# A change to a kernel

A Trainium2 kernel in Tile. Each change is traced through the code before it is run; then its result is given, and at the end why.

## The inputs

From the reference program:

~~~python
D_MODEL = 1024
BATCH = 1
SEQ = 512
DEPTH = 2
POOL_GROUPS = 4
POOL_WINDOWS = (2, 4, 8, 16)
POOL_WIDTH = 3 * D_MODEL // 8
POOL_GROUP_DIM = POOL_WIDTH // POOL_GROUPS
CONV_WIDTH = 3 * D_MODEL // 8
HEAD_DIM = 64
DIL_CONFIGS = ((128, 1), (512, 4), (2048, 16))
HEADS_PER_GROUP = 4
ATTN_HEADS = HEADS_PER_GROUP * len(DIL_CONFIGS)
ATTN_WIDTH = ATTN_HEADS * HEAD_DIM
ATTN_OUT_WIDTH = HEADS_PER_GROUP * HEAD_DIM
ROT_DIM = HEAD_DIM // 4
ROPE_THETA = 500000.0
QUERY_BLOCK = 128
N_BRANCHES = 3
IN_SPLITS = (POOL_WIDTH, CONV_WIDTH, CONV_WIDTH, CONV_WIDTH, ATTN_WIDTH, ATTN_WIDTH, ATTN_WIDTH, N_BRANCHES * D_MODEL)
IN_WIDTH = POOL_WIDTH + 3 * CONV_WIDTH + 3 * ATTN_WIDTH + N_BRANCHES * D_MODEL
MEM_LEN = 256
MEM_HEADS = 4
MEM_HEAD_DIM = D_MODEL // 8
MEM_WIDTH = MEM_HEADS * MEM_HEAD_DIM
D_FF = ((8 * D_MODEL // 3 + 127) // 128) * 128
CONV_K = 3
RMS_EPS = 1e-6
GRID_W = 64
CTX_LEN = 256
ROPE_THETA_2 = 10000.0
ROPE_FREQS = HEAD_DIM // 4
A_HEADS = 8
def setup_inputs(seed=0):
    out = dict(first_inputs(seed))
    for name, value in second_inputs(seed + 1).items():
        if name != "x":
            out[name + "_2"] = value
    return out
def setup_inputs(seed=0):
    import zlib
    import numpy as np
    out = dict(_drawn_inputs(seed))
    spreads = {}
    factors = {'b_mod_2': 2.853,
     'norm_g_2': 4.641,
     'qk_norm_a_2': 8.0,
     'diff_lambda_2': 5.485,
     'diff_subln_2': 8.0,
     'sink_c_2': 8.0,
     'rpb_d_2': 8.0}
    for name, (base, spread) in spreads.items():
        noise = np.random.default_rng([zlib.crc32(name.encode()), seed]).standard_normal(out[name].shape)
        drawn = base * np.exp(spread * noise) if base else spread * noise
        out[name] = __import__('jax').numpy.asarray(drawn.astype(out[name].dtype))
    for name, factor in factors.items():
        out[name] = (out[name] * factor).astype(out[name].dtype)
    return out
~~~

## The kernel

This version passes the check below. Parts that the changes do not touch are left out, as marked.

~~~python
import math
from contextlib import ExitStack
import numpy as np
import concourse.bass as bass
import concourse.tile as tile
from concourse import mybir
from concourse.masks import make_identity
F32 = mybir.dt.float32
F32R = mybir.dt.float32r
BF16 = mybir.dt.bfloat16
I32 = mybir.dt.int32
AF = mybir.ActivationFunctionType
ALU = mybir.AluOpType
AX = mybir.AxisListType.X
PSUM = bass.MemoryType.PSUM
DRAM = bass.MemoryType.DRAM
P = 128
D = 1024
T = 512
NB = T // P
KD = D // P
EPS = 1e-6
NEG = -1e30
POOLW = 384
GATE0 = 4 * 384 + 3 * 768
MEM = 256
# ... lines 27 to 33 stand in the diff
    return ap.rearrange("p (i r) -> p r i", r=NB)
def block_view(ap):
    return ap.rearrange("p (r i) -> p r i", r=NB)
def blk(b):
    return slice(b * P, (b + 1) * P)
def drain(gen):
    for _ in gen:
        pass
class Act(list):
    ready = None
    def at(self, k, b):
        return tuple(z[:, blk(b)] for z in self[k])
    def block(self, b):
        if self.ready is not None:
            self.ready(b)
def chain(*gens):
    for g in gens:
        yield from g
def mix(main, fills, ahead=0.0):
    fills = list(fills)
    b = 0.0
    while b < ahead:
        b += next(fills[0][0], ahead)
    a = b = 0.0
    for c in main:
        a += c
        while fills and b < fills[0][1] * a:
            d = next(fills[0][0], None)
            if d is None:
                fills.pop(0)
# ... lines 64 to 66 left out
class Core:
    def __init__(self, nc, tc, es, I):
        self.nc, self.tc, self.I = nc, tc, I
        pool = lambda name, **kw: es.enter_context(tc.tile_pool(name=name, bufs=1, **kw))
        self.cp = pool("const")
        self.wp = pool("wstream")
        self.ap = pool("acts")
        self.sp = pool("small")
# ... lines 75 to 81 left out
        self.zero = self.cp.tile([P, 1], F32, name="zero")
        nc.vector.memset(self.zero, 0.0)
        self.evac = 0
        self.bg = None
# ... lines 86 to 91 left out
    def pe(self, us):
# ... lines 93 to 97 left out
        if self.bg is not None and self.clk >= self.next_tick and not self.hold_bg:
            self.next_tick = self.clk + CONFIG["tick"] / 10
            with self.tc.high_priority(offset=-CONFIG["bg"]):
                next(self.bg, None)
    def defer(self, us, key, fn):
        self.later.append((self.clk + us, key, fn))
    def need(self, key):
        while True:
            z = next((z for z in self.later if z[1][:len(key)] == key), None)
# ... lines 107 to 111 left out
        a = Act((hl[0][:, k], hl[1][:, k]) for k in range(KD))
        a.ready = lambda b: self.need((hl[2], b))
        return a
    def key(self, name):
        self.n_key += 1
        return f"{name}{self.n_key}"
    def ps1(self, n=512):
        return self.pp.tile([P, n], F32, tag="mm", name="mm", bufs=CONFIG["mm"])
    def ps2(self):
        return self.pp.tile([P, 1024], F32, tag="wide", name="wide", bufs=CONFIG["wide"])
    def t4(self, n=1024, dt=F32):
        return self.ap.tile([P, n], dt, tag="t4", name="t4", bufs=CONFIG["t4"])
    def a4(self, shape, dt=F32):
        return self.ap.tile([P] + list(shape), dt, tag="a4", name="a4", bufs=CONFIG["a4"])
    def pair(self, n=T):
        t = self.a4([2, n], F32R)
        return t[:, 0], t[:, 1]
    def hT(self):
        h = self.ap.tile([P, KD, T], F32R, tag="hTh", name="hTh", bufs=1)
        l = self.ap.tile([P, KD, T], F32R, tag="hTl", name="hTl", bufs=1)
        return h, l, self.key("h")
    def cT(self):
        a = self.ap.tile([P, 2, KD, CTX], F32R, tag="acc", name="acc", bufs=1)
        return a[:, 0], a[:, 1], self.key("c")
# ... lines 136 to 142 stand in the diff
    def row(self, src):
        t = self.a4([src.shape[-1]])
        self.nc.sync.dma_start(out=t, in_=src.to_broadcast([P, src.shape[-1]]))
        return t
    def load(self, src):
        t = self.a4([D])
        self.nc.sync.dma_start(out=t, in_=src)
        return t
    def w(self, *args):
        with self.tc.high_priority(offset=CONFIG["wp"]):
            return self.w_piece(*args)
    def w_piece(self, src, k0, nk, c0, ncol, pairs=False):
        nc = self.nc
        raw = self.wp.tile([P, nk, ncol], F32, tag="wraw", name="wraw", bufs=CONFIG["raw"])
        if pairs and k0 < 4:
            for e in range(2):
                r0 = 256 * e + 64 * k0
                nc.sync.dma_start(out=raw[64 * e:64 * e + 64],
                                  in_=src[r0:r0 + 64 * nk, c0:c0 + ncol].rearrange("(k p) n -> p k n", p=64))
        else:
            nc.sync.dma_start(
                out=raw, in_=src[k0 * P:(k0 + nk) * P, c0:c0 + ncol].rearrange("(k p) n -> p k n", p=P)
            )
        h = self.wp.tile([P, nk, ncol], F32R, tag="wh", name="wh", bufs=CONFIG["w"])
        nc.scalar.copy(h, raw)
        l = self.wp.tile([P, nk, ncol], F32R, tag="wl", name="wl", bufs=CONFIG["w"])
        nc.vector.tensor_sub(l, raw, as32(h))
        return h, l
    def mm3(self, out, L, R, first, last):
        mm = self.nc.tensor.matmul
        mm(out, L[0], R[0], start=first, stop=False)
        mm(out, L[0], R[1], start=False, stop=False)
        mm(out, L[1], R[0], start=False, stop=last)
    def split(self, h, l, src, scale=1.0):
        nc = self.nc
        if scale == 1.0:
            nc.scalar.copy(h, src)
            nc.vector.tensor_sub(l, src, as32(h))
        else:
            nc.scalar.activation(h, src, AF.Copy, scale=scale)
            nc.vector.scalar_tensor_tensor(l, src, scale, as32(h), op0=ALU.mult, op1=ALU.subtract)
    def rstd(self, parts):
        nc = self.nc
        n = parts[0].shape[-1]
        v = self.sm(n)
        if len(parts) == 2:
            nc.vector.tensor_scalar(v, parts[0], parts[1], EPS, op0=ALU.add, op1=ALU.add)
        else:
            nc.vector.tensor_scalar(v, parts[0], EPS, None, op0=ALU.add)
        r = self.sm(n)
        nc.gpsimd.tensor_tensor(r, v, self.mhalf.to_broadcast([P, n]) if n > 1 else self.mhalf, op=ALU.pow)
        return r
    def sq(self, src, n=D):
        ss = self.sm()
        self.nc.scalar.activation(self.junk[:, :src.shape[-1]], src, AF.Square, scale=n ** -0.5, accum_out=ss)
        return ss
    def prenorm(self, x, g, hT, b, d, shift=None):
# ... lines 200 to 203 left out
        for s in cs:
            nc.vector.scalar_tensor_tensor(xs[:, s], x[:, s], r, g[:, s], op0=ALU.mult, op1=ALU.mult)
# ... lines 206 to 208 left out
        def later():
            pt = self.ps2()
            pv = pt.rearrange("p (k t) -> p k t", k=KD)
            for k in range(KD):
                nc.tensor.transpose(pt[:, blk(k)], xs[:, blk(k)], self.ident)
            for i in range(2):
                o = [z[i] if isinstance(z, list) else z[:, 4 * i:4 * i + 4] for z in hT[:2]]
                self.split(o[0][:, :, blk(b)], o[1][:, :, blk(b)], pv[:, 4 * i:4 * i + 4])
        self.defer(CONFIG["d_" + d] / 10, (hT[2], b), later)
# ... lines 218 to 221 left out
    def postnorm(self, x, parts):
        r = self.rstd([p[1] for p in parts])
        for i, (y, _) in enumerate(parts):
            z = x[:, i * 512:(i + 1) * 512]
            self.nc.vector.scalar_tensor_tensor(z, y, r, z, op0=ALU.mult, op1=ALU.add)
    def postnorm2(self, x, ys, g):
        t = self.t4()
        cs = (slice(0, 512), slice(512, 1024))
        self.postnorm(x, [self.gained(y, g[:, s], t[:, s]) for y, s in zip(ys, cs)])
    def fm(self, src, col, act, n=T):
        w = self.w(src, 0, KD, col, P)
        ps = self.ps1(n)
        self.fm_into(ps, w, act, 0, n)
        return ps
    def fm_into(self, ps, w, act, a, b):
        for t in range(a // P, (b + P - 1) // P):
            act.block(t)
        for k in range(KD):
            self.mm3(ps[:, a:b], (w[0][:, k], w[1][:, k]), (act[k][0][:, a:b], act[k][1][:, a:b]), k == 0, k == KD - 1)
            if (k + 1) % CONFIG["sf"] == 0:
                self.pe((b - a) * 3 * CONFIG["sf"] / 2370)
# ... lines 243 to 245 left out
    def halves(self, ws, act):
        pss = [self.ps1() for _ in ws]
        self.hold = True
        for a, b in ((0, 256), (256, 512)):
            for w, ps in zip(ws, pss):
# ... lines 251 to 253 left out
    def tm_into(self, ps, ws, act, b):
# ... lines 255 to 257 left out
        for k in range(nk):
            wh, wl = ws[k // kpp]
            self.mm3(ps, act.at(k, b), (wh[:, k % kpp], wl[:, k % kpp]), k == 0, k == nk - 1)
            if (k + 1) % CONFIG["st"] == 0 or k == nk - 1:
                self.pe(ps.shape[-1] * 3 * (k % CONFIG["st"] + 1) / 2370)
# ... lines 263 to 265 left out
    def tm(self, src, c0, n, acts, evac, between=None, ws=None):
        ws = ws or self.tm_w(src, KD, c0, n)
        for i, (act, blocks, base) in enumerate(acts):
# ... lines 269 to 272 left out
            for b in range(blocks):
                ps = self.ps1(n)
# ... lines 275 to 277 left out
    def softmax2(self, p, S, nmx, den, n):
        nc = self.nc
        v3 = lambda z: z.rearrange("p (b k) -> p b k", b=2)
        nc.vector.tensor_reduce(nmx, v3(S[:, :2 * n]), axis=AX, op=ALU.max, negate=True)
        for i in range(2):
            z = slice(i * n, (i + 1) * n)
            nc.scalar.activation(p[:, z], S[:, z], AF.Exp, bias=nmx[:, i:i + 1], scale=1.0, accum_out=den[:, i:i + 1])
        nc.vector.reciprocal(den, den)
        nc.vector.tensor_mul(v3(p), v3(p), den.rearrange("p (b o) -> p b o", o=1).to_broadcast([P, 2, n]))
    def pair_scores(self, S, segs):
        for c0, n, q, k in segs:
            for i, j in ((0, 0), (0, 1), (1, 0)):
                for e in range(2):
                    z = slice(64 * e, 64 * e + 64)
                    self.nc.tensor.matmul(S[e][:, c0:c0 + n], q[i][z], k[j][z], start=i == 0 and j == 0, stop=i == 1)
    def neg_min(self, out, S, add, acc, start=3e38):
        self.nc.vector.tensor_tensor_reduce(out=out, in0=S, in1=add, scale=-1.0, scalar=start, op0=ALU.add, op1=ALU.min, accum_out=acc)
# ... lines 295 to 299 left out
    def exp2(self, p, nmx, extra=None):
        nc = self.nc
        den = self.sm(2)
# ... lines 303 to 315 left out
    def keys_T(self, ps, n):
        nc = self.nc
        todo = [p[:, blk(m)] for p in ps for m in range(n)]
        out, held = [], []
        for a in range(0, len(todo), 8):
            part = todo[a:a + 8]
            pT = self.t4(len(part) * P)
            held.append(pT)
            for b in range(0, len(part), 4):
                z = part[b:b + 4]
                pt = self.ps1(len(z) * P)
                for i, t in enumerate(z):
                    nc.tensor.transpose(pt[:, blk(i)], t, self.ident)
                o = pT[:, b * P:(b + len(z)) * P]
                if (self.evac >> ((a + b) // 4)) & 1:
                    nc.vector.tensor_copy(o, pt)
                else:
                    nc.scalar.copy(o, pt)
            out += [pT[:, blk(i)] for i in range(len(part))]
        return [out[i * n:(i + 1) * n] for i in range(len(ps))], held
# ... lines 336 to 349 left out
    def pipe(self, units, lag=1, order=0):
# ... lines 351 to 355 left out
        def behind(n):
# ... lines 357 to 359 left out
            if wait and len(wait) >= n:
                _, _, _, t, v = wait.pop(0)
# ... lines 362 to 366 left out
        for u in units:
# ... lines 368 to 378 left out
            wait.append(u)
# ... lines 380 to 397 left out
    ], axis=1)
# ... lines 399 to 415 left out
    for _ in range(n):
# ... lines 417 to 422 left out
def rope1_tables(core, pos, inv):
# ... lines 424 to 435 left out
    parts = iter(range(4))
# ... lines 437 to 448 left out
    for rep in range(2):
# ... lines 450 to 455 left out
        terms = sorted(
            [(c * u, t, c) for t, u in ((hi, 2.0 ** 20), (mid, 2.0 ** 10), (q, 1.0)) for c in C],
            key=lambda z: -z[0],
        )
        for _, t, c in terms:
# ... lines 461 to 470 left out
class Block1:
# ... lines 472 to 474 left out
        nc, I, cp = self.c.nc, self.c.I, self.c.cp
# ... lines 476 to 610 left out
    def attend(self):
# ... lines 612 to 616 left out
        units = []
        po, qs = {}, {}
        order = [(hp, r) for hp in range(2) for r in range(NB)]
        def prep(i):
            if i < len(order):
                hp, r = order[i]
                t = c.t4(768, F32R).rearrange("p (z g t) -> p z g t", z=2, g=3)
                c.split(t[:, 0], t[:, 1], q[r].rearrange("p (g h) t -> p h g t", h=2)[:, hp])
                qs[i] = t
        for i, (hp, r) in enumerate(order):
            st = {}
            def s(i=i, hp=hp, r=r, st=st):
                if i == 0:
                    prep(0)
                t = qs.pop(i)
                S = [c.ps2(), c.ps2()]
                segs = []
                for g in range(3):
                    k = kT[hp][g] if g == 0 else tuple(z[:, blk(r)] for z in kT[hp][g])
                    segs.append(((0, 512, 640)[g], (512, 128, 128)[g], (t[:, 0, g], t[:, 1, g]), k))
                c.pair_scores(S, segs)
                p = [c.t4(768), c.t4(768)]
                mx = c.sm(2)
                for e in range(2):
                    c.neg_min(p[e], S[e][:, :768], self.mask[:, r], mx[:, e:e + 1])
                st["m"] = c.exp2(p, mx)
                st["p"] = p
                prep(i + 1)
            def t(st=st):
                st["pT"], _ = c.keys_T(st["p"], 6)
# ... lines 647 to 677 left out
        c, nc, I = self.c, self.c.nc, self.c.I
# ... lines 679 to 697 left out
        for q, ps in zip(self.mq, c.fm_halves(c.I["w_mq"][l], [j * P for j in range(4)], act)):
            nc.scalar.activation(q, ps, AF.Copy, scale=128 ** -0.5)
    def mem_attend(self, done):
# ... lines 701 to 704 left out
        units = []
        po = {}
        for r in range(NB):
            for j in (0, 2):
                st = {}
                def s(r=r, j=j, st=st):
                    S = c.ps2()
                    p, nmx, den = c.t4(2 * MEM), c.sm(2), c.sm(2)
                    for i in range(2):
                        nc.tensor.matmul(S[:, i * MEM:(i + 1) * MEM], self.mq[j + i][:, blk(r)], kT[:, j + i], start=True, stop=True)
                    c.softmax2(p, S, nmx, den, MEM)
                    st["p"] = p
                def t(st=st):
                    (st["pT"],), _ = c.keys_T([st["p"]], 4)
# ... lines 719 to 756 left out
    def ffn(self, l, act, gpost, finish, early):
# ... lines 758 to 798 left out
        def emit_down(ci):
            ks = chunks[ci]
# ... lines 801 to 832 left out
    def run(self, finish_last, early_last):
        c, nc, I = self.c, self.c.nc, self.c.I
        src = [I["x"].rearrange("(i r) d -> i r d", r=NB)[:, r] for r in range(NB)]
        hT = c.hT()
        with c.tc.high_priority(offset=1000):
# ... lines 838 to 846 left out
        for l in range(2):
# ... lines 848 to 892 left out
            done = []
# ... lines 894 to 924 left out
        self.blocks = blocks
# ... lines 926 to 930 left out
        self.blocks = blocks
# ... lines 932 to 937 left out
CTX = 256
NCB = CTX // P
HALF = slice(0, 64), slice(64, 128)
KEYS = T + CTX
# ... lines 942 to 969 left out
class Mod:
    def __init__(self, core):
        self.c = core
    done = 0
# ... lines 974 to 977 left out
        c, nc, I = self.c, self.c.nc, self.c.I
# ... lines 979 to 983 left out
        self.raw = c.dram([2, 2, 6 * D])
# ... lines 985 to 1031 left out
        ps = c.ps1()
        for i, (acc, _) in enumerate(rows):
# ... lines 1034 to 1036 left out
        for i, (_, dst) in enumerate(rows):
# ... lines 1038 to 1062 left out
class Block2:
    def __init__(self, core, mod):
        self.c, self.m = core, mod
    def consts(self):
        c, nc, I = self.c, self.c.nc, self.c.I
# ... lines 1068 to 1094 left out
        sm = c.sm(2)
        nc.vector.tensor_reduce(sm, pr, axis=AX, op=ALU.add)
        nc.scalar.activation(sm, sm, AF.Exp)
        lam0 = 0.8 - 0.6
        self.nlam = take(1)
# ... lines 1100 to 1120 left out
        nc.scalar.activation(qe(sq), eq, AF.Square, scale=0.125)
# ... lines 1122 to 1126 left out
        nc.vector.tensor_reduce(ss, v3(sq), axis=AX, op=ALU.add)
# ... lines 1128 to 1144 left out
    def to_T(self, t, dsts, scale, key):
# ... lines 1146 to 1157 left out
        c.defer(CONFIG["d_head"] / 10, (key,), later)
    def q_dst(self, dst, b):
        if b < NB:
            return [(0, 2, dst[0][0][:, :, blk(b)]), (2, 4, dst[0][1][:, :, blk(b)])]
        return [(0, 4, dst[1][:, :, blk(b - NB)])]
    def proj_a(self, l, xa, ca, ctx_q):
# ... lines 1164 to 1168 left out
        Q = [c.a4([2, T]) for _ in range(2)], (c.a4([4, CTX]) if ctx_q else None)
        def ev_q(b, ps):
# ... lines 1171 to 1174 left out
            nc.scalar.copy(t.rearrange("p (q e d) -> p e q d", e=2, d=64),
# ... lines 1176 to 1179 left out
        xs, cs = (xa, NB, 0), (ca, NCB, NB)
        yield from c.tm(src, 0, 512, [cs, xs] if ctx_q else [xs], ev_q)
        k = c.a4([KEYS], F32R), c.a4([KEYS], F32R)
        v = c.a4([NB + NCB, P])
        def k_out(b):
            return lambda pv: c.split(k[0][:, blk(b)], k[1][:, blk(b)], pv[:, 0])
        def ev_kv(b, ps):
            nc.scalar.copy(v[:, b], ps[:, 128:256])
# ... lines 1188 to 1191 left out
            nc.scalar.copy(t, ps[:, :128])
# ... lines 1193 to 1195 left out
        yield from c.tm(src, 512, 256, [xs, cs], ev_kv)
        self.A = Q, k, v
    def proj_b(self, xa, ca):
        c, nc = self.c, self.c.nc
        src = c.I["w_in2"][0]
        xs, cs = (xa, NB, 0), (ca, NCB, NB)
        qb = [c.a4([2, T]) for _ in range(2)], c.a4([4, CTX])
        def ev(b, ps, dsts, scale):
            t = c.t4(512)
            nc.scalar.copy(t, ps)
            if b < NB:
                self.rope(t, 8, b)
            self.to_T(t, dsts, scale, "B")
        yield from c.tm(src, 768, 512, [xs, cs], lambda b, ps: ev(b, ps, self.q_dst(qb, b), 0.125))
        kx, kc = [c.a4([2, T]) for _ in range(2)], c.a4([4, CTX])
        yield from c.tm(src, 1280, 512, [xs, cs], lambda b, ps: ev(
            b, ps, [(0, 2, kx[0][:, :, blk(b)]), (2, 4, kx[1][:, :, blk(b)])] if b < NB else [(0, 4, kc[:, :, blk(b - NB)])], 1.0))
        vb = [c.a4([2, 512]) for _ in range(3)]
        yield from c.tm(src, 1792, 512, [xs, cs], lambda b, ps: nc.scalar.copy(vb[b // 2][:, b % 2], ps))
        c.need(("B",))
        K = [c.ap.tile([P, 4, KEYS], F32R, tag=z, name=z, bufs=1) for z in ("hTh", "hTl")]
        for i in range(2):
            c.split(K[0][:, 2 * i:2 * i + 2, :T], K[1][:, 2 * i:2 * i + 2, :T], kx[i])
        c.split(K[0][:, :, T:], K[1][:, :, T:], kc)
        self.B = qb, K, vb
    def proj_d(self, xa, ca):
        c, nc = self.c, self.c.nc
        src = c.I["w_in2"][1]
        vd = [c.a4([2, 512]) for _ in range(3)]
        yield from c.tm(src, 1792, 512, [(xa, NB, 0), (ca, NCB, NB)], lambda b, ps: nc.scalar.copy(vd[b // 2][:, b % 2], ps))
        q2 = [c.a4([2, T]) for _ in range(2)]
        for m in range(4):
            ps = c.fm(src, 768 + m * P, xa)
            nc.scalar.activation(q2[m // 2][:, m % 2], ps, AF.Copy, scale=0.125)
            yield 5.2
        kx = [c.pair() for _ in range(4)]
        kc = [c.a4([4, CTX], F32R) for _ in range(2)]
        kd = [(kx[m], (kc[0][:, m], kc[1][:, m])) for m in range(4)]
        ws = []
        for i, (act, n) in enumerate(((xa, T), (ca, CTX))):
            for m in range(4):
                if i == 0:
                    ws.append(c.w(src, 0, KD, 1280 + m * P, P))
                ps = c.ps1(n)
# ... lines 1240 to 1245 left out
    def ktiles(self, b):
        return list(range(NB + NCB)) if b < NB else list(range(NB, NB + NCB))
    def gqa_units(self, outs, cost, soft, vrange, avail):
# ... lines 1249 to 1251 left out
        units, qs = [], {}
        def prep(kt):
            if kt < 4:
                qs[kt] = c.split_t4([Q[0][kt // 2][:, kt % 2]], T)
        for kt in range(4):
            po = {}
            for b in range(NB):
                st = {}
                def s(kt=kt, b=b, st=st):
                    if kt == 0 and b == 0:
                        prep(0)
                    *st["p"], st["m"] = soft(kt, b, [c.ps2(), c.ps2()], [z[:, blk(b)] for z in qs[kt]], k)
                    if b == 1:
                        prep(kt + 1)
                def t(st=st):
                    p, n = st["p"]
                    st["pT"], st["t"] = c.keys_T(p, n)
                def v(kt=kt, b=b, po=po, st=st):
                    if b == 0:
                        po["t"] = c.ps1()
                    c.pv(po["t"][:, blk(b)], st["pT"], [[va[:, m, HALF[e]] for m in vrange(b)] for e in range(2)])
                    if b == NB - 1:
                        f = outs(kt)
                        c.split(f[0], f[1], po["t"])
                        if kt == 3:
                            avail.append("first")
                units.append((cost, s, lambda st=st: st["m"](), t, v))
        return units
    def attend_a(self, outs, avail):
        c, nc = self.c, self.c.nc
        def soft(kt, b, S, q, k):
            c.pair_scores(S, [(0, T, q, [z[:, :T] for z in k]), (T, CTX, q, [z[:, T:] for z in k])])
            p = [c.t4(KEYS), c.t4(KEYS)]
            return p, KEYS // P, c.exp2(p, c.out_neg(p, S, KEYS))
        return self.gqa_units(outs, 4.0, soft, self.ktiles, avail)
    def attend_actx(self, outs):
        c, nc = self.c, self.c.nc
        Q, k, va = self.A
        units = []
        for kt in range(4):
            st = {}
            def s(kt=kt, st=st):
                q = c.split_t4([Q[1][:, kt]], CTX)
                S = [c.ps2(), c.ps2()]
                c.pair_scores(S, [(i * CTX, CTX, [z[:, blk(i)] for z in q], [z[:, T:] for z in k]) for i in range(NCB)])
                st["p"] = [c.t4(2 * CTX), c.t4(2 * CTX)]
                for e in range(2):
                    c.softmax2(st["p"][e], S[e], c.sm(2), c.sm(2), CTX)
            def t(st=st):
                st["pT"], _ = c.keys_T(st["p"], 4)
            def v(kt=kt, st=st):
                po = c.ps1(CTX)
                vs = [[va[:, NB + m, HALF[e]] for m in range(NCB)] for e in range(2)]
                for i in range(NCB):
                    c.pv(po[:, blk(i)], [z[2 * i:2 * i + 2] for z in st["pT"]], vs)
# ... lines 1307 to 1372 stand in the diff
        def scale():
            nc.vector.tensor_mul(rd, rd, r)
            for h in range(4):
                nc.vector.scalar_tensor_tensor(t[:, blk(h)], po[:, blk(h)], rd[:, h:h + 1], self.subln,
                                               op0=ALU.mult, op1=ALU.mult)
            c.defer(CONFIG["d_sub"] / 10, (key, i), later)
        def later():
            pt = c.ps1()
            for h in range(4):
                nc.tensor.transpose(pt[:, blk(h)], t[:, blk(h)], c.ident)
            c.split(*outs(i), pt.rearrange("p (h t) -> p h t", h=4))
            if done is not None:
                done.append(b)
        c.defer(CONFIG["d_ss"] / 10, (key, i), scale)
    def attend_c(self, outs, avail):
        c, nc = self.c, self.c.nc
        def rng(b):
            return max(b - 1, 0), min(b + 2, NB)
        def soft(kt, b, S, q, k):
            lo, hi = rng(b)
            nl = hi - lo
            n = (nl + 2) * P
            mo = {0: P, NB - 1: 5 * P}.get(b, 0)
            c.pair_scores(S, [(T - nl * P, nl * P, q, [z[:, lo * P:hi * P] for z in k]), (T, CTX, q, [z[:, T:] for z in k])])
            p = [c.t4(n), c.t4(n)]
            mx = c.sm(2)
            sk = [self.nsink[:, kt + 4 * e:kt + 4 * e + 1] for e in range(2)]
            for e in range(2):
                c.neg_min(p[e], S[e][:, T - nl * P:KEYS], self.band[:, mo:mo + n], mx[:, e:e + 1], sk[e])
            return p, nl + 2, c.exp2(p, mx, sk)
        return self.gqa_units(outs, 3.2, soft, lambda b: list(range(*rng(b))) + [NB, NB + 1], avail)
    def load_bias(self):
        c, nc = self.c, self.c.nc
        self.U = []
        for tag in ("hTh", "hTl"):
            u = c.ap.tile([P, 4, 14, 64], F32, tag=tag, name=tag, bufs=1)
            for i in range(4):
                nc.sync.dma_start(out=u[:, i], in_=c.I["rpb"][len(self.U)])
                self.U.append(u[:, i])
    def attend_d(self, outs, done):
        c, nc = self.c, self.c.nc
        qd, kd, vd = self.B
        units, qs = [], {}
        def prep(b):
            if b < NB:
                qs[b] = [z.rearrange("p (k t) -> p k t", k=4) for z in c.split_t4([z[:, :, blk(b)] for z in qd], 4 * P)]
        for b in range(NB):
            po = {}
            for kt in range(4):
                st = {}
                def s(kt=kt, b=b, st=st):
                    if kt == 0 and b == 0:
                        prep(0)
                    S = [c.ps2(), c.ps2()]
                    q = [z[:, kt] for z in qs[b]]
                    c.pair_scores(S, [(0, T, q, kd[kt][0]), (T, CTX, q, kd[kt][1])])
                    p = [c.t4(KEYS), c.t4(KEYS)]
                    m1, mx = c.sm(2), c.sm(2)
                    for e in range(2):
                        c.neg_min(p[e][:, :512], S[e][:, :512],
                                  self.U[2 * kt + e][:, 6 - 2 * b:14 - 2 * b].rearrange("p s k -> p (s k)"), m1[:, e:e + 1])
                        c.neg_min(p[e][:, 512:], S[e][:, 512:768], self.band[:, 3 * P:5 * P], mx[:, e:e + 1], m1[:, e:e + 1])
                    st["m"] = c.exp2(p, mx)
                    st["p"] = p
                    if kt == 2:
                        prep(b + 1)
                def t(st=st):
                    st["pT"], _ = c.keys_T(st["p"], 6)
                def v(kt=kt, b=b, po=po, st=st):
                    if kt == 0:
                        po["t"] = c.ps1()
                    vs = [[vd[m // 2][:, m % 2, (2 * kt + i) * 64:(2 * kt + i) * 64 + 64] for m in range(6)] for i in range(2)]
                    c.pv(po["t"][:, blk(kt)], st["pT"], vs)
                    if kt == 3:
                        pv = po["t"].rearrange("p (k t) -> p k t", k=4)
                        c.split(outs[0][:, :, blk(b)], outs[1][:, :, blk(b)], pv)
                        done.append(b)
                units.append((4.0, s, lambda st=st: st["m"](), t, v))
        return units
    def out_first(self, l, out, y0, s0, avail):
        c, nc = self.c, self.c.nc
        w = c.I["w_out2"][l]
        so = CONFIG["so"]
        while "first" not in avail:
            yield 0.2
        ws = c.tm_w(w, KD, 0, 512, True)
        oX, _ = out()
        def part(ps, act, i, ks):
            for z in ks:
                c.mm3(ps, act.at(z, i), (ws[z // 2][0][:, z % 2], ws[z // 2][1][:, z % 2]), z == ks[0], z == ks[-1])
                if (z + 1) % so == 0:
                    c.pe(so * 0.65)
                    if z < ks[-1]:
                        yield so * 0.65
        for b in range(NB):
            if b % 2 == 0:
                y2 = c.a4([D]) if l else c.t4()
            y0[b] = y2[:, (b % 2) * 512:(b % 2) * 512 + 512]
            ps = c.ps1()
            yield from part(ps, oX, b, range(KD // 2))
            nc.scalar.copy(y0[b], ps)
            yield so * 0.65
        while 0 not in avail:
            yield 0.2
        oT, oC = out()
        order = list(range(NB))
        if oC:
            order[NB - 1:NB - 1] = range(NB, NB + NCB)
        for b in order:
            while min(b, NB) not in avail and NB not in avail:
                yield 0.2
            act, i = (oT, b) if b < NB else (oC, b - NB)
            act.block(i)
            ps = c.ps1()
            if b < NB:
                yield from part(ps, act, i, range(KD // 2, KD))
                nc.vector.tensor_add(y0[b], y0[b], ps)
            else:
                if i == 0:
                    y2 = c.a4([D])
                y0[b] = y2[:, i * 512:i * 512 + 512]
                yield from part(ps, act, i, range(KD))
                nc.scalar.copy(y0[b], ps)
            s0[b] = c.sq(y0[b])
            yield so * 0.65
    def out_proj(self, l, oT, oC, csrc, cdst, y0, s0):
        c, nc = self.c, self.c.nc
        w = c.I["w_out2"][l]
        acts = [(oT, NB, 0)] + ([(oC, NCB, NB)] if oC else [])
        def parts(b, ps, g):
# ... lines 1503 to 1505 left out
        st = {"x": [self.m.row(l, 0, i) for i in (2, 3, 4)]}
        def between():
            st["c"] = [self.m.row(l, 1, i) for i in (2, 3, 4)]
            st["cT"] = [c.a4([KD // 2, CTX], F32R) for _ in range(4)]
            st["key"] = c.key("c")
        def ev(b, ps):
            if b < NB:
                g = st["x"]
                c.postnorm(self.x[b], parts(b, ps, g[0]))
# ... lines 1515 to 1517 left out
            x = c.load(csrc[blk(b - NB)])
            y1 = c.t4(512)
            nc.scalar.copy(y1, ps)
            s1 = c.sq(y1)
            def later():
                nc.vector.tensor_mul(y0[b], y0[b], g[0][:, :512])
                nc.vector.tensor_mul(y1, y1, g[0][:, 512:])
                c.postnorm(x, [(y0[b], s0[b]), (y1, s1)])
                nc.sync.dma_start(out=cdst[blk(b - NB)], in_=x)
                c.prenorm(x, g[1], (t[0:2], t[2:4], st["key"]), b - NB, "opc", shift=g[2])
            c.defer(CONFIG["d_e1"] / 10, (st["key"], b - NB), later)
        up = c.I["w_mlp_in"][l]
        drain(c.tm(w, 512, 512, acts, ev, between, c.tm_w(w, KD, 512, 512, True)))
        t = st.get("cT")
        cact = None
        if t:
            cact = Act((t[k // 4][:, k % 4], t[2 + k // 4][:, k % 4]) for k in range(KD))
            cact.ready = lambda b: c.need((st["key"], b))
        return c.act(hT), cact
    def mlp(self, l, act, cact, finish_x, finish_c):
# ... lines 1538 to 1540 left out
        yc = [c.a4([D]) for _ in range(NCB)] if cact else []
        ys = [yx[:, b] for b in range(NB)] + yc
        CH = 4
        nch = MLP2 // P // CH
        F, FC = {}, {}
        def relu2(ps, n, f):
            r = c.t4(2 * n)
            nc.scalar.activation(r[:, :n], ps, AF.Relu)
            nc.vector.scalar_tensor_tensor(r[:, n:], ps, 0.0, r[:, :n], op0=ALU.max, op1=ALU.mult)
            c.split(f[0], f[1], r[:, n:])
        def emit_c(m, w):
            if not cact:
                return
            ps = c.ps1(CTX)
            c.fm_into(ps, w, cact, 0, CTX)
            if m % 2 == 0:
                FC["t"] = c.a4([2, 2, CTX], F32R)
            f = FC["t"][:, m % 2, 0], FC["t"][:, m % 2, 1]
            relu2(ps, CTX, f)
            F[m] = F[m], f
        def emit_up(m):
# ... lines 1562 to 1569 left out
            elif m >= CH:
                c.hold_bg = m >= MLP2 // P - CH
                w = c.w(up, 0, KD, m * P, P)
                ps = c.ps1()
# ... lines 1574 to 1577 left out
        def one(ch, b, h, ws):
            ps = c.ps1()
            ks = range(ch * CH, ch * CH + CH)
            fs = Act(F[m][b >= NB] if cact else F[m] for m in ks)
            c.tm_into(ps, ws, fs, b if b < NB else b - NB)
            y = ys[b][:, h * 512:(h + 1) * 512]
            if ch == 0:
                nc.scalar.copy(y, ps)
# ... lines 1586 to 1588 left out
        def emit_down(ch):
            get = lambda h: [c.w(down, ch * CH + i, 2, h * 512, 512) for i in range(0, CH, 2)]
            if ch < nch - 1:
                for h in range(2):
                    ws = get(h)
# ... lines 1594 to 1596 left out
            wss = [get(0), get(1)]
# ... lines 1598 to 1610 left out
    def ctx_in(self):
# ... lines 1612 to 1614 left out
        for b in range(NCB):
            c.prenorm(c.load(c.I["ctx"][blk(b)]), ga, cT, b, "ctx", shift=gb)
        return cT
    def run(self, xsrc, hT, cT, out):
        c, nc, I = self.c, self.c.nc, self.c.I
        ctx0, ctx1 = I["ctx"], c.dram([CTX, D])
        xa, ca = c.act(hT), c.act(cT)
        drain(self.proj_a(0, xa, ca, True))
        oA = [None] * 4
        pb = self.proj_b(xa, ca)
        def out_a(kt):
            oA[kt] = c.pair()
            return oA[kt]
        oC, oB, avail, y0, s0 = [], {}, [], {}, {}
        def out_b(i):
            oB[i] = c.a4([2, 4, P], F32R)
            return oB[i][:, 0], oB[i][:, 1]
        def out_in():
            aX, aC = Halves(oA, oB), Act(oC)
            aX.ready = lambda b: c.need(("subx", b))
            aC.ready = lambda b: c.need(("subc", b))
            return aX, aC
        last = self.out_first(0, out_in, y0, s0, avail)
        def units():
            c.evac = CONFIG["eva"]
            yield from self.attend_a(out_a, avail)
            drain(pb)
# ... lines 1642 to 1656 stand in the diff
        self.x = [c.load(s) for s in xsrc]
        act, cact = self.out_proj(0, *out_in(), ctx0, ctx1, y0, s0)
        keep = c.dram([NB, P, D])
        st = {}
        def fin_x():
            self.m.finish(2)
            rows = [self.m.row(0, 0, 5), self.m.row(1, 0, 0), self.m.row(1, 0, 1)]
            st["hT"] = c.hT()
            def f(b, ys):
                c.postnorm2(self.x[b], ys, rows[0])
                c.prenorm(self.x[b], rows[1], st["hT"], b, "mlp", shift=rows[2])
                nc.sync.dma_start(out=keep[b], in_=self.x[b])
            return f
        def fin_c():
            rows = [self.m.row(0, 1, 5), self.m.row(1, 1, 0), self.m.row(1, 1, 1)]
            st["cT"] = c.cT()
            def f(b, ys):
                x = c.load(ctx1[blk(b)])
                def later():
                    c.postnorm2(x, ys, rows[0])
                    c.prenorm(x, rows[1], st["cT"], b, "mlpc", shift=rows[2])
                c.defer(CONFIG["d_e2"] / 10, (st["cT"][2], b), later)
            return f
        self.mlp(0, act, cact, fin_x, fin_c)
# ... lines 1681 to 1687 left out
        oD, avail, y0, s0 = [], [], {}, {}
        def out_in():
            return Act(oC2 + [(oD[0][:, k], oD[1][:, k]) for k in range(4)]), None
        last = self.out_first(1, out_in, y0, s0, avail)
        def units():
            c.evac = CONFIG["evc"]
            yield from self.attend_c(out_c, avail)
            drain(pb)
            c.evac = CONFIG["evd"]
            z = c.ap.tile([P, 2, 4, T], F32R, tag="acc", name="acc", bufs=1)
            oD.extend((z[:, 0], z[:, 1]))
            yield from self.attend_d(oD, avail)
        mix(c.pipe(units(), CONFIG["lagc"], CONFIG["oc"]), [(pb, CONFIG["mixc"] / 100), (last, CONFIG["mixo1"] / 100)], CONFIG["fc"])
        drain(last)
        self.x = [c.load(keep[b]) for b in range(NB)]
        act, _ = self.out_proj(1, *out_in(), None, None, y0, s0)
        def fin_last():
            row = self.m.row(1, 0, 5)
            def f(b, ys):
                c.postnorm2(self.x[b], ys, row)
                for h in range(2):
                    cs = slice(512 * h, 512 * h + 512)
                    nc.sync.dma_start(out=out[blk(b), cs], in_=self.x[b][:, cs])
            return f
        self.mlp(1, act, None, fin_last, None)
def build(nc, tc, I, out):
    with ExitStack() as es:
# ... lines 1715 to 1718 left out
        st = {}
        keep = core.dram([NB, P, D])
        def start():
            b1.consts()
            mod.start()
            core.bg = mod.work()
# ... lines 1725 to 1738 left out
def arrays_of(inp):
# ... lines 1740 to 1750 left out
    tiles = ((0, 0), (1, 0), (0, 1), (1, 1), (2, 1), (1, 2), (2, 2))
    A["pool_w"] = np.stack([bd[:, P * a:P * a + P, P * b:P * b + P] for a, b in tiles], axis=1).transpose(2, 0, 1, 3)
# ... lines 1753 to 1755 left out
    A["c2"] = np.stack([inp["c_2"][0], inp["c_ctx_2"]], axis=-1).reshape(KD, P, 2).transpose(1, 0, 2)
# ... lines 1757 to 1768 left out
def kernel(**inputs):
    import concourse.bacc as bacc
    from concourse.bass_utils import run_bass_kernel_spmd
    arrays = arrays_of({k: np.asarray(v) for k, v in inputs.items()})
    nc = bacc.Bacc("TRN2", target_bir_lowering=False, num_devices=1, dynamic_dma_scratch_size=256)
    I = {
        k: nc.dram_tensor(f"in_{k}", v.shape, mybir.dt.from_np(v.dtype), kind="ExternalInput").ap()
        for k, v in arrays.items()
    }
# ... lines 1778 to 1782 left out
~~~

## The check

Each version is built for the chip and then run in the instruction-level simulator with its race detector on. The run must end, and the outputs must be finite and agree with the reference within bounds. A version can fail by a data race, a semaphore race, a deadlock, NaN or inf, wrong values, a read of memory that it has not written, or a refusal by the build. The simulator fills memory that was never written with NaN and refuses most reads of bytes that still belong to an earlier tile. Tile gives a tile its slot at its first write; tiles of one tag take their slots in the order in which the code first writes them, while other ready work may be reordered; a deadlock over slots is found when the kernel is built.

## Change 1, to the kernel above

~~~diff
--- before.py
+++ after.py
@@ -27,7 +27,7 @@
 DFF = 2816
 NF = DFF // P
 ROT_HALF = 8
-CONFIG = dict(wp=150, s1=16, s2=1, mixo0=45, mixo1=45, so=2, st=2, sf=8, d_e1=60, d_e2=60, d_hn=60, eva=2, evb=2, evc=2, o1=3, om=0, oa=3, oc=3, evd=2, fa=15, fc=10, w1=2, slack=8, sm=4, sr=1, d_ss=25, d_sub=70, mix1=165, mixm=130, laga=2, lagc=2, lag1=1, lagm=1, mixa=115, mixc=140, sz0=[6, 4, 4, 4, 4], sz1=[6, 4, 4, 4, 4], tick=60, bg=1500, d_mem=180, d_wmo=130, d_wout=180, d_in=60, d_ffn=80, d_op=60, d_opc=80, d_mlp=130, d_mlpc=120, d_last=200, d_ctx=100, d_rope=40, d_head=110, d_mod=100, raw=4, w=4, t4=10, a4=18, mm=4, wide=2, ev1=2)
+CONFIG = dict(wp=150, mixo0=45, mixo1=45, so=2, st=2, sf=8, d_e1=60, d_e2=60, d_hn=60, eva=2, evb=2, evc=2, o1=3, om=0, oa=3, oc=3, evd=2, fa=15, fc=10, w1=2, slack=8, d_ss=25, d_sub=70, mix1=165, mixm=130, laga=2, lagc=2, lag1=1, lagm=1, mixa=115, mixc=140, sz0=[6, 4, 4, 4, 4], sz1=[6, 4, 4, 4, 4], tick=60, bg=1500, d_mem=180, d_wmo=130, d_wout=180, d_in=60, d_ffn=80, d_op=60, d_opc=80, d_mlp=130, d_mlpc=120, d_last=200, d_ctx=100, d_rope=40, d_head=110, d_mod=100, raw=4, w=4, t4=10, a4=18, mm=4, wide=2, ev1=2)
 def as32(ap):
     return ap.bitcast(F32)
 def class_view(ap):
@@ -136,7 +136,7 @@
     def acc(self, shape):
         return self.ap.tile([P] + list(shape), F32, tag="acc", name="acc", bufs=1)
     def sm(self, n=1):
-        return self.sp.tile([P, n], F32, tag=f"sm{n}", name=f"sm{n}", bufs={1: 16, 2: 12}.get(n, 6))
+        return self.sp.tile([P, n], F32, tag=f"sm{n}", name=f"sm{n}", bufs={1: 16, 2: 12, 4: 16}.get(n, 6))
     def dram(self, shape):
         self.n_dram += 1
         return self.dp.tile(shape, F32, name=f"dr{self.n_dram}")
@@ -1307,66 +1307,77 @@
                 c.split(outs[kt][0], outs[kt][1], po)
             units.append((2.7, s, None, t, v))
         return units
-    def attend_b(self, outs, blocks, key, done=None):
+    def attend_b(self, outs, outs_c, done):
         c, nc = self.c, self.c.nc
         qb, K, vb = self.B
-        units, qs, rd = [], {}, {}
+        units, qs, den, po = [], {}, {}, {}
         def prep(b):
-            if b in blocks:
+            if b < NB + NCB:
                 src = [z[:, :, blk(b)] for z in qb[0]] if b < NB else [qb[1][:, :, blk(b - NB)]]
                 qs[b] = [z.rearrange("p (h t) -> p h t", h=4) for z in c.split_t4(src, 4 * P)]
-        for b in blocks:
-            po = {}
-            x0, n = (0, KEYS) if b < NB else (T, CTX)
-            for h in range(4):
-                st = {}
-                def s(b=b, h=h, x0=x0, n=n, st=st):
-                    if h == 0 and b == blocks[0]:
-                        prep(b)
-                    S = [c.ps2(), c.ps2()]
-                    q = [z[:, h] for z in qs[b]]
-                    c.pair_scores(S, [(a - x0, w, q, [z[:, h, a:a + w] for z in K])
-                                      for a, w in ((0, T), (T, CTX)) if a >= x0])
-                    den = c.sm(2)
-                    p = [c.t4(n), c.t4(n)]
-                    nmx = c.sm(2)
-                    nc.scalar.copy(p[1], S[1][:, :n])
-                    c.neg_min(p[0], S[0][:, :n], c.zero.to_broadcast([P, n]), nmx[:, 0:1])
-                    nc.vector.tensor_reduce(nmx[:, 1:2], p[1], axis=AX, op=ALU.max, negate=True)
+        def scores(S, b, h, o):
+            if h == 0:
+                if b not in qs:
+                    prep(b)
+                den[b] = c.sm(4), c.sm(4)
+            q = [z[:, h] for z in qs[b]]
+            c.pair_scores(S, [(o + a - (0 if b < NB else T), w, q, [z[:, h, a:a + w] for z in K])
+                              for a, w in ((0, T), (T, CTX)) if b < NB or a >= T])
+            if h == 2 and b != NB - 1:
+                prep(b + 1)
+        def value(b, h, aT):
+            if h == 0:
+                po[b] = c.ps1()
+            ks = self.ktiles(b)
+            for i, m in enumerate(ks):
+                nc.tensor.matmul(po[b][:, blk(h)], aT[i], vb[m // 2][:, m % 2, blk(h)], start=i == 0, stop=i == len(ks) - 1)
+            if h == 3:
+                x = b < NB
+                self.subnorm(po.pop(b), den.pop(b)[0], b, outs if x else outs_c, "subx" if x else "subc",
+                             b if x else b - NB, done if x else None)
+        for i in range(4 * NB):
+            parts = [(i // 4, i % 4, 0, KEYS)] + ([(NB + i // 4, i % 4, KEYS, CTX)] if i < 4 * NCB else [])
+            n = sum(z[3] for z in parts)
+            st = {}
+            def s(parts=parts, n=n, st=st):
+                S = [c.ps2(), c.ps2()]
+                for b, h, o, _ in parts:
+                    scores(S, b, h, o)
+                p = st["p"] = [c.t4(n), c.t4(n)]
+                nc.scalar.copy(p[1], S[1][:, :n])
+                nm = [c.sm(2) for _ in parts]
+                for (b, h, o, w), nmx in zip(parts, nm):
+                    c.neg_min(p[0][:, o:o + w], S[0][:, o:o + w], c.zero.to_broadcast([P, w]), nmx[:, 0:1])
+                for (b, h, o, w), nmx in zip(parts, nm):
+                    nc.vector.tensor_reduce(nmx[:, 1:2], p[1][:, o:o + w], axis=AX, op=ALU.max, negate=True)
+                for (b, h, o, w), nmx in zip(parts, nm):
                     for j in range(2):
-                        nc.scalar.activation(p[j], p[j], AF.Exp, bias=nmx[:, j:j + 1], scale=(-1.0, 1.0)[j], accum_out=den[:, j:j + 1])
-                    st["p"] = p, den
-                    if h == 2:
-                        prep(b + 1)
-                def m(b=b, h=h, st=st):
-                    p, den = st["p"]
-                    if h == 0:
-                        rd[b] = c.sm(4)
-                    r, w = c.sm(2), c.sm()
-                    nc.vector.reciprocal(r, den)
-                    nc.vector.tensor_copy(rd[b][:, h:h + 1], r[:, 0:1])
-                    nc.vector.scalar_tensor_tensor(w, den[:, 0:1], r[:, 1:2], self.nlam, op0=ALU.mult, op1=ALU.mult)
-                    nc.vector.scalar_tensor_tensor(p[0], p[1], w, p[0], op0=ALU.mult, op1=ALU.add)
-                def t(n=n // P, st=st):
-                    (st["aT"],), _ = c.keys_T([st["p"][0][0]], n)
-                def v(b=b, h=h, st=st, po=po):
-                    if h == 0:
-                        po["t"] = c.ps1()
-                    ks = self.ktiles(b)
-                    for i, m in enumerate(ks):
-                        nc.tensor.matmul(po["t"][:, blk(h)], st["aT"][i], vb[m // 2][:, m % 2, blk(h)],
-                                         start=i == 0, stop=i == len(ks) - 1)
-                    if h == 3:
-                        self.subnorm(po["t"], rd.pop(b), b, outs, key, b - blocks[0], done)
-                units.append((3.1 if b < NB else 1.1, s, m, t, v))
+                        nc.scalar.activation(p[j][:, o:o + w], p[j][:, o:o + w], AF.Exp, bias=nmx[:, j:j + 1],
+                                             scale=(-1.0, 1.0)[j], accum_out=den[b][j][:, h:h + 1])
+            def m(parts=parts, st=st):
+                p = st["p"]
+                for b, h, o, n in parts:
+                    w = c.sm()
+                    nc.vector.reciprocal(w, den[b][1][:, h:h + 1])
+                    nc.vector.scalar_tensor_tensor(w, den[b][0][:, h:h + 1], w, self.nlam, op0=ALU.mult, op1=ALU.mult)
+                    nc.vector.scalar_tensor_tensor(p[0][:, o:o + n], p[1][:, o:o + n], w, p[0][:, o:o + n],
+                                                   op0=ALU.mult, op1=ALU.add)
+            def t(n=n // P, st=st):
+                (st["aT"],), _ = c.keys_T([st["p"][0]], n)
+            def v(parts=parts, st=st):
+                for b, h, o, n in parts:
+                    value(b, h, st["aT"][o // P:(o + n) // P])
+            units.append((3.1 if len(parts) == 1 else 4.2, s, m, t, v))
         return units
-    def subnorm(self, po, rd, b, outs, key, i, done):
+    def subnorm(self, po, den, b, outs, key, i, done):
         c, nc = self.c, self.c.nc
         t, sq = c.t4(512), c.t4(512)
         v3 = lambda z: z.rearrange("p (h d) -> p h d", d=P)
         nc.scalar.activation(sq, po, AF.Square, scale=128 ** -0.5)
         ss = c.sm(4)
         nc.vector.tensor_reduce(ss, v3(sq), axis=AX, op=ALU.add)
+        rd = c.sm(4)
+        nc.vector.reciprocal(rd, den)
         nc.vector.tensor_mul(ss, ss, rd)
         nc.vector.tensor_mul(ss, ss, rd)
         r = c.rstd([ss])
@@ -1642,15 +1653,13 @@
             oc = c.ap.tile([P, 2, KD, CTX], F32R, tag="acc", name="acc", bufs=1)
             oC.extend((oc[:, 0, k], oc[:, 1, k]) for k in range(KD))
             c.evac = CONFIG["evb"]
-            side = chain(self.attend_actx(oC), self.attend_b(
-                lambda i: tuple(oc[:, z, 4:, blk(i)] for z in range(2)), [NB, NB + 1], "subc"))
-            for i, u in enumerate(self.attend_b(out_b, list(range(NB)), "subx", avail)):
+            side = iter(self.attend_actx(oC))
+            for i, u in enumerate(self.attend_b(out_b, lambda i: tuple(oc[:, z, 4:, blk(i)] for z in range(2)), avail)):
                 yield u
-                if i < CONFIG["s1"] and i % CONFIG["s2"] == 0 or i >= CONFIG["s1"] and i % CONFIG["sm"] == CONFIG["sr"]:
+                if i >= 4 * NCB - 4:
                     z = next(side, None)
                     if z is not None:
                         yield z
-            yield from side
         mix(c.pipe(units(), CONFIG["laga"], CONFIG["oa"]), [(pb, CONFIG["mixa"] / 100), (last, CONFIG["mixo0"] / 100)], CONFIG["fa"])
         avail.append(NB)
         drain(last)
~~~

### Trace

1. The diff in order.
 - CONFIG loses `s1`, `s2`, `sm` and `sr`.
 - `sm(4)` goes from 6 to 16 slots.
 - `attend_b` fuses each context unit of blocks 4 and 5 with an x unit. S tiles use up to 1024 columns, p tiles are up to 1024 wide, `den` becomes a pair of `sm(4)` tiles per block, and `po` becomes one dict keyed by block.
 - `m` computes the lambda weight in place in one `sm()` tile.
 - `subnorm` takes `den` and forms `rd` itself.
 - `run` yields the context-A units at i ≥ 4 and drops the trailing `yield from side`.

2. Loop by hand, with NB=4, NCB=2, T=512, KEYS=768.
 - i=0: parts (0,0,0,768) and (4,0,768,256), n=1024.
 - i=5: (1,1,0,768) and (5,1,768,256).
 - i=7: (1,3) and (5,3).
 - i=8: only (2,0,0,768), n=768. i=15: (3,3,0,768).

 Blocks 0 to 5 each get h=0..3 exactly once, in order.

3. Score columns. For x the segment starts are 0+0 and 0+512. For context, `o + a - T` = 768+512-512 = 768, width 256, ending at 1024. `ps2` is [P, 1024] fp32, 4 KiB, two banks. No segment crosses column 512, so no matmul spans banks.
 Could the context `start=True` destroy the x scores in columns 512..767 of the same bank? The Trainium skill's PSUM page says the first matmul of a group clears written-bits over the whole bank, not the data. `pair_scores` finishes all three products of one segment before the next, and the context call follows the x call, so the x group is already closed and its data stays. The two e halves go to different tiles S[0] and S[1].

4. Queries. i=0 runs `prep(0)` and `prep(4)`. i=2 runs `prep(1)` after block 0, then `prep(5)`. i=6 runs `prep(2)`, and `prep(6)` is stopped by `if b < NB + NCB`. i=10 runs `prep(3)`. At i=14, `b != NB - 1` is false, so block 4 is not rebuilt. Every `qs[b]` exists before use.

5. Softmax bytes. `scalar.copy(p[1], S[1][:, :n])` fills all n columns. The `neg_min` calls fill p[0] on 0..767 and 768..1023, so no NaN column remains. p[0] holds -S and its accumulator holds -max, so `scale=-1.0` with that bias gives exp(S-max). p[1] holds S with scale +1.0 and a negated max. Each part has its own `nmx`, and both columns are written before the Exp reads them.
 The Exp accumulators go to `den[b][j][:, h:h+1]`. Is a column read before it is written? `m` reads only column h of its own unit, and `subnorm` reads all four only at h==3, after four units have written them.

6. Late lookup of `den`. `den.pop(b)` happens in `v` at h==3. The removed code likewise filled `rd[b]` in `m` and popped it in `v`, so `m` comes first for the same unit. Blocks have distinct keys, so i=4 cannot overwrite den[0].

7. Arithmetic of `m`. w = 1/den1, then (den0·w)·nlam, then p0 += w·p1: the same values as before. The second instruction writes `w` while using it as the pointer scalar, with one element per partition and identical bytes, so no shifted overlap exists. `subnorm` forms `rd = 1/den0`, multiplies ss by rd twice, and `scale` captures that `rd`. The values match the old `rd[b]`.

8. Values. `keys_T` with 8 tiles takes one t4 of 1024 columns. x uses aT[0:6] with key tiles 0..5. Context uses aT[6:8] with key tiles 4 and 5. The counts match `ktiles`. Each head's group in `po[b]` closes before the next opens, and po[0] and po[4] are separate `mm` tiles.

9. PSUM slots, mm=4. po[0] and po[4] are held until the deferred `scale`, due 2.5 later. `out_first` may hold one more across a yield, and `keys_T` needs one: four in total, so it fits. Can `v` of unit 4 ask for po[1] and po[5] before the scales are emitted? That would need five. Unit 4 has cost 4.2, above 2.5, and the old interleaving also held an x and a context accumulator. The body of `pipe` that advances the clock is left out, so this rests on the costs.

10. t4 slots, 10. At i=2, live tiles in code order are qs 0, 4, 1, 5, two p of unit 2, up to two of unit 1 and at least one of unit 0: nine or so. In the old code, at x block 1 and context block 4 with h=2, four qs tiles were also live, with the same p tiles and `y2` of `out_first` as well. At i=3 the last reads of qs[0] and qs[4] come before p is written.
 At i=5: qs 1 and 5, p of 5, both p of a context-A unit, p[0] of 4, two subnorm `t` tiles and one `y2` make about ten. The old code at x block 2 held two `y2` tiles with similar company. This is tight, and the emission order is not visible, but no cycle follows from the printed lines.

11. Small and a4 slots. `sm(4)`: four den tiles for one pair, four for the next, and up to four per subnorm (ss, rd, and v and r in `rstd`) give at most 16. v dies at once, so it fits. With the old 6 it would not.
 a4: the A tiles Q[1], k (two) and v now live at least until i=7. With qb 3, vb 3 and oA 4 that is 14, and oB[0] makes 15 of 18.

12. The side units. `attend_actx` has four units. i=4, 5, 6 and 7 yield one each, so dropping `yield from side` loses none. They fill oC[0..3], and `subnorm` fills oc's upper half through `outs_c`. The keys "subx" and "subc", with indices b and b-NB, match the `need` calls. From `attend_b`, `avail` gets x blocks only.

13. Space. Ten more `sm(4)` slots cost a few hundred bytes per partition. The full total cannot be formed, as the constants are left out. Of the removed CONFIG names, the printed lines used them only in the replaced loop.

14. Weighing. Indices, signs, written columns and accumulation groups all close. The riskiest new access is the context score group sharing the second bank of S with the x scores. It closes on `pair_scores` finishing each segment before the next. What remains is slot pressure in t4 and mm, which could show as a deadlock at build but is not shown by any printed line. The forecast is a pass.

Verdict before the run: it passes the check (chance of passing: 77 in 100).

### Result

The version passed the check. It also gave the right result on a Trainium2 chip.

## Why change 1 passed

A near version deadlocked:

~~~text
DeadlockException: Deadlock detected!
Tile wh_19287 (needed by I-19288, InstTensorCopy from kernel.py::167) is waiting for a slot of tag 'wh' (without tag= or offset=, a tile's tag is its name) of pool 'wstream' (bufs=4); all of that tag's slots are held by wh_17948, wh_17955, wh_17961, wh_17967.
Tile wraw_19634 (needed by I-19635, InstDMACopy from kernel.py::163) is waiting for a slot of tag 'wraw' (without tag= or offset=, a tile's tag is its name) of pool 'wstream' (bufs=4); all of that tag's slots are held by wraw_19284, wraw_19291, wraw_19298, wraw_19304.
[cut]
~~~

From that version to this one:

~~~diff
--- before.py
+++ after.py
@@ -137,5 +137,5 @@
         return self.ap.tile([P] + list(shape), F32, tag="acc", name="acc", bufs=1)
     def sm(self, n=1):
-        return self.sp.tile([P, n], F32, tag=f"sm{n}", name=f"sm{n}", bufs={1: 16, 2: 12}.get(n, 6))
+        return self.sp.tile([P, n], F32, tag=f"sm{n}", name=f"sm{n}", bufs={1: 16, 2: 12, 4: 16}.get(n, 6))
     def dram(self, shape):
         self.n_dram += 1
~~~

The place that could most easily break is the `sm4` pool. Each fused block pair now holds `den[b] = c.sm(4), c.sm(4)` twice, so blocks 0 and 4 take four tiles and blocks 1 and 5 four more at i=4. Inside `subnorm`, `ss`, `rd` and the two tiles of `rstd` come on top. `den[b][0]` is last read by `nc.vector.reciprocal(rd, den)`, so it is freed only after `rd` and, before it in code order, `ss` have slots.

With six slots the likely cycle is this. `m` of unit 3 frees `den[0][1]` and `den[4][1]`, leaving `den[0][0]`, `den[4][0]` and the four tiles of blocks 1 and 5: all six. `ss` then finds no slot, and `rd`, whose reciprocal would free `den[0][0]`, stands behind it. This assumes that the lag puts unit 4's accumulators before the `subnorm` of unit 3; the body of `pipe` is left out.

`4: 16` prevents it: 8 `den` tiles and 4 for each of two `subnorm` calls make 16. The near version differs only there. The printed part of its message names `wh` and `wraw`, likely stalled behind blocked matmuls, and not `sm4`; the rest is cut. The deciding rule, first writes of a tag in code order, comes from the stated check.

The trace in hindsight. The forecast was right. Step 11 decided it: its bound of 16 recounts as 8 `den` tiles plus 4 for each of two `subnorm` calls, and "With the old 6 it would not" agrees with the near version. It did not give the cycle through `rd`. The last step named the shared bank of S as the riskiest access; the near version shows that `sm4` was the place that broke. Steps 9 and 10 rested on the left-out body of `pipe` and on estimated lifetimes; the pass settles for the build and the simulator that neither `mm` nor `t4` deadlocks, and the chip run gave the right result.

To carry over. When a change keeps small accumulator tiles alive across a whole block and fuses two blocks, count that tag's live tiles at the block boundary, including the tiles that the freeing instruction itself must first write.
